# A change to a kernel

A Trainium2 kernel in raw Bass. Each change is traced through the code before it is run; then its result is given, and at the end why.

## The inputs

From the reference program:

~~~python
D_MODEL = 1024
BATCH = 1
SEQ = 512
DEPTH = 2
DEC_BATCH = 8
DEC_SEQ = 1
PAST_LEN = 4096
PAGE_SIZE = 128
N_BRANCH = 4
BR_WIDTH = D_MODEL // N_BRANCH
HEAD_DIM = 64
N_HEADS = BR_WIDTH // HEAD_DIM
RW_H = N_HEADS
RET_H = N_HEADS
GDN_H = N_HEADS
HG_H = N_HEADS
RW_LORA_W = D_MODEL // 16
RW_LORA_A = D_MODEL // 16
RW_LORA_G = D_MODEL // 8
RW_COLS = 3 * BR_WIDTH + RW_LORA_W + RW_LORA_A + RW_LORA_G
RW_GN_EPS = 64e-5
RET_COLS = 4 * BR_WIDTH
ROPE_BASE = 10000.0
GDN_CONV = 4
GDN_CONV_CH = 3 * BR_WIDTH
GDN_COLS = 4 * BR_WIDTH + 2 * GDN_H
HG_COLS = 4 * BR_WIDTH
GATE_COLS = N_BRANCH * D_MODEL
OFF_RET = RW_COLS
OFF_GDN = OFF_RET + RET_COLS
OFF_HG = OFF_GDN + GDN_COLS
OFF_GATE = OFF_HG + HG_COLS
IN_COLS = OFF_GATE + GATE_COLS
D_FF = ((8 * D_MODEL + 3 * 256 - 1) // (3 * 256)) * 256
CHUNK = 64
NORM_EPS = 1e-6
kernel_name = 'hybrid_rwkv7_retnet_gdn_hgrn2_step'
~~~

The reference program's inputs, by name, type and shape:

~~~text
x_prompt: float32 [1, 512, 1024]
x_sample: float32 [8, 1, 1024]
c_prompt: float32 [1, 1024]
c_sample: float32 [8, 1024]
state_rwkv: float32 [2, 8, 4, 64, 64]
state_rwkv_shift: float32 [2, 8, 1, 1024]
state_ret: float32 [2, 8, 4, 64, 64]
state_gdn: float32 [2, 8, 4, 64, 64]
state_gdn_conv: float32 [2, 8, 3, 768]
state_hgrn: float32 [2, 8, 4, 64, 64]
ada_w: float32 [2, 1024, 6144]
ada_b: float32 [2, 6144]
norm_mix_w: float32 [2, 1024]
w_in: float32 [2, 1024, 8200]
rw_mu: float32 [2, 1024]
rw_w0: float32 [2, 256]
rw_w2: float32 [2, 64, 256]
rw_a0: float32 [2, 256]
rw_a2: float32 [2, 64, 256]
rw_g2: float32 [2, 128, 256]
rw_k_k: float32 [2, 256]
rw_k_a: float32 [2, 256]
rw_r_k: float32 [2, 4, 64]
rw_ln_w: float32 [2, 256]
rw_ln_b: float32 [2, 256]
gdn_conv_w: float32 [2, 4, 768]
gdn_a_log: float32 [2, 4]
gdn_dt_bias: float32 [2, 4]
gdn_norm_w: float32 [2, 64]
hg_lb_logits: float32 [2, 256]
hg_norm_w: float32 [2, 256]
w_branch: float32 [2, 4, 256, 1024]
w_out: float32 [2, 1024, 1024]
norm_ffn_w: float32 [2, 1024]
w_gate_up: float32 [2, 1024, 5632]
w_down: float32 [2, 2816, 1024]
final_norm_w: float32 [1024]
~~~

## The kernel

This version passes the check below. Parts that the changes do not touch are left out, as marked.

~~~python
from contextlib import ExitStack
import numpy as np
import concourse.bass as bass
from concourse import mybir
F32 = mybir.dt.float32
F32R = mybir.dt.float32r
U8 = mybir.dt.uint8
ALU = mybir.AluOpType
ACT = mybir.ActivationFunctionType
AX_X = mybir.AxisListType.X
P128 = 128
D = 1024
KT = D // P128
SEQ, DEC = 512, 8
TT = SEQ + DEC
HALF = TT // 2
DEPTH = 2
# ... lines 18 to 24 left out
NMOD = 1 + DEC
RING = 4
LEVELS = 7
NSLOT = 8
HG, RW, GD, RT = range(4)
PLACE = {RW: 0, RT: 1, GD: 2, HG: 3}
NEXP = -float(np.exp(-0.5))
def columns(*named):
    at, out = 0, {}
    for name, n in named:
        out[name] = (at, n)
        at += n
    return out, at
PARAMS, NPARAM = columns(
# ... lines 39 to 41 left out
CONSTS, NCONST = columns(
    ("ident", 128), ("ones", 128), ("blocks", 128), ("rot", 128), ("row0", 128), ("row64", 128), ("incl", 128),
    ("strict", 128), ("i64", 64), ("sel", 256), ("ret_chunk", 8), ("ret_step", 16), ("eps", 1), ("gn_eps", 1),
    ("one", 1), ("zero", 1))
N_ROPE = 2 * TT
N_RET = 4 * CH + 2 * CH + 2 * CH
# ... lines 48 to 53 stand in the diff
PARTS = (("lo", "hi"), ("hi", "lo"), ("hi", "hi"))
PARTS_BESIDE = {HG: 4, RW: 2, GD: 0, RT: 2}
DIAGONAL = 5
BEFORE = {HG: [12, 8, 8, 8, 8], RW: [7, 11, 7, 12, 10, 10, 8, 8] + [5] * DIAGONAL,
          GD: [4, 4, 4, 4, 4, 6, 4, 4, 10, 8, 8, 4] + [5] * DIAGONAL,
          RT: [8, 4, 8]}
PAIR = {HG: [4] * (LEVELS + 1) + [4, 4], RW: [3, 3, 3, 3, 4, 4],
        GD: [4, 4, 3, 3, 4, 4], RT: [3, 3, 3]}
AFTER = {HG: [8, 4, 4, 4], RW: [8, 4, 4, 4, 4], GD: [8, 4, 4, 4], RT: [8, 4, 4, 4]}
IDLE = {n: BEFORE[n] + 2 * PAIR[n] + AFTER[n] for n in range(4)}
STAGES = {n: len(x) for n, x in IDLE.items()}
def plan_layer():
    def gates(n):
        return [("gate", n, m) for m in range(KT)]
    def project(n):
        return [("proj", n, m) for m in range(8)] + ([("beta", n, 0)] if n == GD else [])
    def with_modulation(n, tasks):
        m = N_ADA_FIRST + ADA_STEP * sum(PARTS_BESIDE[x] for x in range(n))
# ... lines 72 to 78 stand in the diff
    beside = {HG: project(RW), RW: gates(HG) + project(GD), GD: gates(RW) + project(RT), RT: gates(GD)}
    beside = {n: with_modulation(n, tasks) for n, tasks in beside.items()}
    plan = project(HG)
    for n in (HG, RW, GD, RT):
        tasks, stages, given, idle = beside[n], STAGES[n], 0, 0
        for i in range(stages):
            plan.append(("mix", n, i))
            idle += IDLE[n][i]
            now = int(len(tasks) * idle / sum(IDLE[n][:-1]) + 1e-9)
            plan += tasks[given:now]
# ... lines 89 to 107 stand in the diff
    def next(self, sem):
        self.n[sem.num] = self.n.get(sem.num, 0) + 1
        return self.n[sem.num]
def build(nc, xt, wall, wbranch, wsmall, params, lora, cond, consts, masks, rope, rettab, logits, fnorm, shift,
          convst, states, y_out, pst_out, sst_out, shift_out, conv_out, xsave):
    plan = plan_layer()
    ctx = ExitStack()
    with ctx:
        def sb(name, shape, dt=F32):
            return ctx.enter_context(nc.sbuf_tensor(name, shape, dt))
        n_ring, n_h, n_pj = RING * 8 * P128, KT * TT, 2 * 8 * TT
# ... lines 119 to 122 left out
        def placed(name, at, shape, dt=F32):
            return nc.alloc_sbuf_tensor_at(name, shape, dt, offset=region_base + 4 * at)
        ring = placed("ring", 0, [P128, RING, 8, P128])
        ring_lo = placed("ring_lo", 0, [P128, RING, 8, P128], F32R)
# ... lines 127 to 135 left out
        assert (2 * FT + 2) * TT <= n_arena + n_pj
        H_hi = sb("H_hi", [P128, KT, TT], F32R)
        w_hi = sb("w_hi", [P128, 2, 8, P128], F32R)
# ... lines 139 to 150 left out
        CS = sb("CS", [P128, (KT - 1) * NMOD + QUARTER])
        CSK = CS[:, 0:KT * NMOD].rearrange("p (k n) -> p k n", k=KT)
        PICK = sb("PICK", [P128, NMOD])
        MOD = sb("MOD", [P128, N_ADA, NMOD])
# ... lines 155 to 159 left out
        SHO = sb("SHO", [P128, 8, NMOD])
        CVI = sb("CVI", [P128, 6, 3, DEC])
        CVO = sb("CVO", [P128, 6, 3, NMOD])
# ... lines 163 to 174 left out
        WK = arena[:, 0:at_tok].rearrange("p (w t i) -> p w t i", w=NSLOT, t=2)
# ... lines 176 to 196 left out
        H_parts, MG_parts, AF_parts = ({"hi": a, "lo": b} for a, b in ((H_hi, H_lo), (MG_hi, MG_lo), (AF_hi, AF_lo)))
# ... lines 198 to 205 left out
        def half_of(lv):
            return slice(256 * (lv % 2), 256 * (lv % 2) + 256)
# ... lines 208 to 223 left out
        def di(i):
            return DI[:, i, :].rearrange("p (t b) -> p t b", t=2)
        def dib(i):
            return DI[:, i, :].unsqueeze(2).to_broadcast([P128, 16, HD])
        INV, INVT = (WK[:, 7].rearrange("p t i -> p (t i)")[:, a:a + 512].rearrange("p (u i) -> p u i", i=BLK)
                     for a in (0, 512))
# ... lines 230 to 235 stand in the diff
        def pj(n, j):
            return PJ[:, n % 2, 2 * j:2 * j + 2, :]
        layer_sems = {}
        for name in ["weights_used", "wb_loaded0", "wb_loaded1", "gemm_done", "evac0", "evac1", "gate_used", "gate_ready",
                     "mix_done_v", "mix_done_a", "operands_v", "operands_a", "for_scalar", "for_vector",
                     "vector_step", "scalar_step", "small_loaded", "state_free", "state_loaded", "store_ready",
                     "stored", "rope_loaded", "branch_ready", "x_ready", "rows_stored", "rows_ready",
                     "hi_made", "pool_step", "parts_ready", "beta_split", "x_saved"] + [f"x_loaded{i}" for i in range(KT // 2)
                     ] + [f"ring{i}" for i in range(RING)]:
            layer_sems[name] = ctx.enter_context(nc.semaphore(name))
        s = layer_sems
        weights_used, wb_loaded = s["weights_used"], [s["wb_loaded0"], s["wb_loaded1"]]
        gemm_done, evac = s["gemm_done"], [s["evac0"], s["evac1"]]
# ... lines 249 to 257 left out
        hi_made, pool_step, parts_ready, beta_split = s["hi_made"], s["pool_step"], s["parts_ready"], s["beta_split"]
        x_saved, x_loaded = s["x_saved"], [s[f"x_loaded{i}"] for i in range(KT // 2)]
        ring_full = [s[f"ring{i}"] for i in range(RING)]
        nums = sorted(x.num for x in s.values())
        assert nums == list(range(nums[0], nums[0] + len(nums)))
# ... lines 263 to 268 left out
        CG = WK[:, 1, 0, 0:KT * NMOD].rearrange("p (k n) -> p k n", k=KT)
        CI = WK[:, 2, 0, 0:KT * NMOD].rearrange("p (k n) -> p k n", k=KT)
        top, total = WK[:, 0, 0, 8:10], WK[:, 0, 0, 24:26]
        MKF = SCF[:, 0:(LEVELS + 1) * P128].rearrange("p (l i) -> p l i", l=LEVELS + 1)
        with nc.Block() as blk:
            @blk.sync
            def _(sp):
                for dst, src in ((X[:, :, :], xt), (CN[:, :], consts), (MKF, masks), (CI, cond),
                                 (LG, logits), (FN[:, :], fnorm)):
                    sp.dma_start(dst, src).then_inc(init_loaded, 16)
                sp.wait_ge(init_loaded, 96)
            @blk.vector
            def _(dve):
                count = Count()
                def step(ins):
                    ins.then_inc(init_step, 1)
                    dve.wait_ge(init_step, count.next(init_step))
# ... lines 286 to 290 left out
                for l in range(DEPTH):
                    step(dve.tensor_tensor(LE[:, l, :], LG[:, l, :], top, ALU.subtract))
                dve.wait_ge(init_act, 2)
                step(dve.tensor_copy(total, LE[:, 0, :]))
                for l in range(1, DEPTH):
                    step(dve.tensor_tensor(total, total, LE[:, l, :], ALU.add))
                step(dve.reciprocal(total, total))
                step(dve.memset(LB[:, 0, :], 0.0))
                step(dve.tensor_reduce(WK[:, 3, 0, 0:8].rearrange("p (h q) -> p q h", h=2),
                                       cst("ident").rearrange("p (q h x) -> p q h x", h=2, x=SBLK), AX_X, ALU.add))
                step(dve.tensor_reduce(HALVES[:, :], WK[:, 3, 0, 0:8].rearrange("p (h q) -> p h q", h=2), AX_X, ALU.add))
                for l in range(1, DEPTH):
                    step(dve.tensor_tensor(LE[:, l, :], LE[:, l, :], total, ALU.mult))
                    step(dve.tensor_tensor(LB[:, l, :], LB[:, l - 1, :], LE[:, l, :], ALU.add))
                step(dve.memset(CS[:, :], 0.0))
                step(dve.tensor_tensor(CSK, CI, CG, ALU.mult))
                step(dve.tensor_reduce(PICK[:, :], cst("ident").rearrange("p (c n) -> p n c", c=4)[:, 0:NMOD, :], AX_X, ALU.add))
            @blk.scalar
            def _(act):
# ... lines 310 to 314 left out
        with nc.Fori(0, DEPTH) as layer:
            blk_cm = nc.Block()
            blk = blk_cm.__enter__()
            def of_layer(x):
                return x[bass.ds(layer, 1)]
            last_use, wb_last, large_count, shared = [], [], 0, 0
            def within(n):
                return [(weights_used, shared + j + 1) for j in range(n)]
# ... lines 323 to 337 stand in the diff
                    large_count += 1
                    if m % 2:
                        wb_last.append(large_count)
            for _ in range(KT + 2 * FT):
                large_count += 1
                last_use.append((gemm_done, large_count))
            for i in range(FT):
                end = 8 * i + 8
                if end % FT:
                    shared += 1
                    last_use.append((weights_used, shared))
                else:
                    last_use.append((gemm_done, large_count + end // FT))
            splits = [(i, kind) for i, (kind, _) in enumerate(wall_tiles()) if kind != "ada"]
            consumer, at = [-1] * N_ADA_FIRST, []
            for x, (kind, n, m) in enumerate(plan):
# ... lines 354 to 363 stand in the diff
                products += 2 if kind == "gate" else kind != "mix"
                if kind == "gate" and n in (RW, GD):
# ... lines 366 to 372 stand in the diff
            def _(sp):
                for dst, src in ((PR[:, :], of_layer(params).rearrange("l p n -> (l p) n")),
                                 (LO[:, :, :], of_layer(lora).rearrange("l p k n -> (l p) k n")),
                                 (wsm[:, :, :], of_layer(wsmall).rearrange("l p k n -> (l p) k n")),
                                 (SHI[:, :, :], of_layer(shift).rearrange("l p k n -> (l p) k n")),
                                 (CVI[:, :, :, :], of_layer(convst).rearrange("l p k j n -> (l p) k j n"))):
# ... lines 379 to 388 stand in the diff
                    i += 1
                for kind, n, m in plan:
# ... lines 391 to 397 stand in the diff
                        load_tile(i)
                        i += 1
                    if kind == "gate" and m % 2:
                        if b >= 2:
                            sp.wait_ge(gemm_done, wb_last[b - 2])
                        sp.dma_start(WB[:, b % 2], wb_l[b]).then_inc(wb_loaded[b % 2], 16)
                        b += 1
                while i < N_WALL:
# ... lines 406 to 408 left out
            def _(pool):
                zero = cst("zero").unsqueeze(2).to_broadcast([P128, 8, P128])
                pool.wait_ge(small_loaded, 80)
                pool.tensor_tensor(wsm_hi[:, :, :], wsm[:, :, :], zero[:, :, 0:64], ALU.add).then_inc(beta_split, 1)
                pool.wait_ge(beta_split, 1)
                pool.tensor_tensor(wsm_lo[:, :, :], wsm[:, :, :], wsm_hi[:, :, :].bitcast(F32), ALU.subtract
                                   ).then_inc(beta_split, 1)
# ... lines 416 to 422 stand in the diff
                    wait_for_tile(pool, j)
                    hi = w_hi[:, j % 2]
                    if j in on_scalar:
# ... lines 426 to 435 stand in the diff
                used = [0, 0]
                def operands(most=FILL, sem=operands_v):
                    fill(most)
                    pe.wait_ge(sem, count.next(sem))
# ... lines 440 to 447 stand in the diff
                    if g >= 2:
                        pe.wait_ge(evac[g % 2], g // 2)
                    return gm[:, g % 2]
                def split_tile():
# ... lines 452 to 458 stand in the diff
                            ins = pe.matmul(out[:, hf, 0:HALF], w[a][:, k, :], src[b][:, k, HALF * hf:HALF * (hf + 1)],
                                            start=first and a == "lo", stop=last and a == b)
                            if last and (a, b, hf) == ("hi", "hi", 1):
# ... lines 462 to 472 stand in the diff
                    yield from large(H_parts, {"hi": wsm_hi, "lo": wsm_lo}, 64)
                def gate(n, m):
                    yield from large(H_parts)
                    if m == 0:
                        pe.wait_ge(branch_ready, count.next(branch_ready))
                    if m % 2 == 0:
                        pe.wait_ge(wb_loaded[m // 2 % 2], 16 * (2 * n + m // 4 + 1))
                    out = bank()
                    for hf in range(2):
                        for k in range(2):
                            ins = pe.matmul(out[:, hf, 0:HALF], WB[:, m // 2 % 2, m % 2, k, :],
                                            Y[:, k, HALF * hf:HALF * (hf + 1)], start=k == 0, stop=k == 1)
# ... lines 485 to 508 stand in the diff
                current = [None]
                begun, finished, due = [0], [0], [0]
                may_begin, mixed = [False], set()
                products_of = [2 if x[0] == "gate" else 1 for x in tasks]
                def begin():
                    kind, n, m = tasks[begun[0]]
# ... lines 515 to 521 stand in the diff
                            and sum(products_of[:i + 1]) <= sum(products_of[:due[0]]) + 2)
                def fill(most=FILL):
                    for _ in range(most):
                        if current[0] is None and may_start():
                            begin()
                        if current[0] is None:
                            break
                        if next(current[0], "end") == "end":
                            current[0] = None
                            finished[0] += 1
                def finish():
# ... lines 533 to 535 left out
                    if current[0] is None:
                        begin()
                    for _ in current[0]:
# ... lines 539 to 541 left out
                def h_tile(k):
                    pe.wait_ge(operands_v, count.next(operands_v))
# ... lines 544 to 562 left out
                def scores(j, cp, kk, qq):
                    for t in range(2):
                        for ci in range(2):
                            for e in range(2):
                                c = slice(CH * (2 * cp + ci), CH * (2 * cp + ci + 1))
                                r = slice(HD * e, HD * (e + 1))
# ... lines 569 to 572 left out
                def diagonal_scores(kk, qq):
                    for t in range(2):
                        for c in range(NC):
                            for b in range(CH // BLK):
                                for e in range(2):
                                    s = slice(CH * c + BLK * b, CH * c + BLK * (b + 1))
                                    r = slice(HD * e, HD * (e + 1))
# ... lines 580 to 583 left out
                def inverse(cp):
                    def blocks():
                        for u in range(8):
                            for a in (0, 2 * BLK):
                                yield u, u // 2 * NC + 2 * cp + u % 2, slice(a, a + BLK), slice(a + BLK, a + 2 * BLK)
# ... lines 589 to 601 left out
                    top, low = slice(0, 2 * BLK), slice(2 * BLK, 4 * BLK)
# ... lines 603 to 612 left out
                def chunk(n, c, qin, ain):
                    cs = slice(CH * c, CH * (c + 1))
# ... lines 615 to 632 left out
                    if c % 2:
                        pe.wait_ge(operands_a, count.next(operands_a))
# ... lines 635 to 676 left out
                def hgrn():
# ... lines 678 to 682 left out
                    to_tokens(0, pj(HG, 2))
                    to_tokens(1, WK[:, 3]).then_inc(mix_done_v, 1)
                    yield
                    for cp in range(2):
                        for lv in range(LEVELS + 1):
                            operands()
                            if lv == 0:
                                scores(lv % 2, cp, pj(HG, 1), pj(HG, 0)).then_inc(mix_done_v, 1)
# ... lines 691 to 693 left out
                        for ci in range(2):
                            chunk(HG, 2 * cp + ci, WK[:, 2], None)
                            yield
                    yield from samples(HG)
                    yield from rms_out()
                def rwkv():
# ... lines 700 to 721 left out
                    for _ in range(DIAGONAL):
# ... lines 723 to 744 left out
                def gdn():
                    for _ in range(6):
                        yield
                    for _ in range(2):
# ... lines 749 to 770 left out
                    for t in range(2):
                        for e in range(2):
                            for b in range(CH // BLK):
                                s = slice(BLK * b, BLK * (b + 1))
# ... lines 775 to 778 left out
                    for _ in range(DIAGONAL):
# ... lines 780 to 811 left out
                        for ci in range(2):
                            chunk(RT, 2 * cp + ci, WK[:, 2], None)
                            yield
                    yield from samples(RT)
                    yield from rms_out()
                pe.wait_ge(small_loaded, 80)
# ... lines 818 to 824 stand in the diff
                mixers = {HG: hgrn(), RW: rwkv(), GD: gdn(), RT: retention()}
                for kind, n, m in plan[1:]:
                    if kind == "mix":
                        next(mixers[n])
                        if m == STAGES[n] - 1:
                            mixed.add(n)
                    else:
                        finish()
                for m in range(KT):
                    for _ in large(MG_parts, due=None if m else (lambda k: pe.wait_ge(x_ready, k + 1))):
                        pass
                pe.wait_ge(operands_v, count.next(operands_v))
                feature_sums()
                for m in range(2 * FT):
                    for _ in large(H_parts, due=None if m else h_tile):
                        pass
                pe.wait_ge(x_ready, KT + 1)
                i, w = 0, None
                for m in range(KT):
                    out = bank()
# ... lines 845 to 850 stand in the diff
                                                AF_parts[b][:, f, HALF * hf:HALF * (hf + 1)],
                                                start=f == 0 and a == "lo", stop=f == FT - 1 and a == b)
                        if f == FT - 1:
                            ins.then_inc(gemm_done, 1)
                        elif i % 8 == 7:
                            ins.then_inc(weights_used, 1)
                        i += 1
            @blk.scalar
            def _(act):
                count = Count()
                g = [0]
                def step(ins, sem=scalar_step):
                    ins.then_inc(sem, 1)
                    act.wait_ge(sem, count.next(sem))
                def from_vector():
                    act.wait_ge(for_scalar, count.next(for_scalar))
                def products():
                    act.wait_ge(mix_done_a, count.next(mix_done_a))
                def rsqrt(out, src, scale, eps, sem=for_vector):
                    step(act.activation(out, src, ACT.Ln, scale=scale, bias=cst(eps)))
                    step(act.activation(out, out, ACT.Exp, scale=-0.5), sem)
                def large_done(columns=HALF):
                    g[0] += 1
                    act.wait_ge(gemm_done, g[0])
# ... lines 875 to 883 stand in the diff
                def norm(sh):
                    from_vector()
                    step(act.activation(H_hi[:, :, SEQ:TT], H[:, :, SEQ:TT], ACT.Copy), for_vector)
                    for k in range(KT):
                        from_vector()
                        step(act.activation(H_hi[:, k, 0:SEQ], H[:, k, 0:SEQ], ACT.Identity,
                                            bias=MOD[:, sh + k, 0:1]), for_vector)
                def round_weights():
                    while rounded[0] < len(splits) and rounded[0] not in on_scalar:
                        rounded[0] += 1
                    j = rounded[0]
# ... lines 895 to 901 stand in the diff
                                  ).then_inc(state_loaded, 16)
                def samples(n):
                    step(act.activation(mark[:, :], cst("one")[0:4], ACT.Copy), for_vector)
                    yield
                    act.wait_ge(store_ready, n + 1)
                    act.dma_start(of_layer(sst_out)[:, n].rearrange("l p b v -> (l p) b v"), SD).then_inc(stored, 16)
                    for e in range(2):
                        r = slice(HD * e, HD * e + HD)
# ... lines 910 to 915 left out
                def take_chunk(c, out):
                    products()
                    step(act.activation(out[:, :, CH * c:CH * (c + 1)],
                                        mx[:, 2, 0:256].rearrange("p (t i) -> p t i", t=2), ACT.Copy), operands_a)
                def inverse():
                    products()
                    for a, sem in ((BLK, scalar_step), (3 * BLK, operands_a)):
                        r = slice(a, a + BLK)
                        step(act.activation(PRODUCT[r, :, 0:BLK], mx[r, 0, 0:8 * BLK].rearrange("p (u i) -> p u i", u=8),
                                            ACT.Copy), sem)
                    yield
                    products()
                    r = slice(2 * BLK, 4 * BLK)
                    step(act.activation(PRODUCT[r, :, :], mx[r, 3, :].rearrange("p (u i) -> p u i", u=8), ACT.Copy),
                         operands_a)
                    yield
                def rms_out(n):
# ... lines 933 to 935 left out
                    dst = pj(n, 3) if n == HG else WK[:, 2]
# ... lines 937 to 939 left out
                def hgrn():
                    load_states(HG)
                    x = pj(HG, 1)
                    act.wait_ge(evac[0], (g[0] + 1) // 2)
                    act.wait_ge(evac[1], g[0] // 2)
                    step(act.activation(WK[:, 0], pj(HG, 0), ACT.Sigmoid))
# ... lines 946 to 972 left out
                    yield from samples(HG)
                    yield from rms_out(HG)
                def rwkv():
# ... lines 976 to 978 left out
                    step(act.activation(MT, units(cst("zero").to_broadcast([P128, P128])), ACT.Copy))
# ... lines 980 to 991 left out
                    step(act.activation(q4(WK[:, 2]), quad, ACT.Copy), for_vector)
# ... lines 993 to 1002 left out
                    p = slice(0, SEQ)
# ... lines 1004 to 1008 left out
                    for _ in range(DIAGONAL):
# ... lines 1010 to 1025 left out
                def gdn():
# ... lines 1027 to 1031 left out
                    for f in range(6):
                        step(act.activation(WK[:, f // 2, f % 2, :], PJ[:, 0, f, :], ACT.Copy, scale=par("conv_w", 18 + f)),
                             for_vector)
                    for _ in range(5):
# ... lines 1036 to 1040 left out
                    for _ in range(2):
# ... lines 1042 to 1052 left out
                    p = slice(0, SEQ)
# ... lines 1054 to 1061 left out
                    for _ in range(DIAGONAL):
# ... lines 1063 to 1076 left out
                def retention():
                    load_states(RT)
                    for _ in range(3):
# ... lines 1080 to 1083 left out
                            take_chunk(2 * cp + ci, WK[:, 6])
                            yield
                    yield from samples(RT)
                    yield from rms_out(RT)
                act.wait_ge(small_loaded, 80)
                step(act.activation(NA[:, :], par("a_log")[0:4], ACT.Exp), for_vector)
# ... lines 1090 to 1096 stand in the diff
                mixers = {HG: hgrn(), RW: rwkv(), GD: gdn(), RT: retention()}
                for x, (kind, n, m) in enumerate(plan):
# ... lines 1099 to 1105 stand in the diff
                        src, done = large_done()
                        act.activation(h2(PJ[:, n % 2, m, :]), src, ACT.Copy).then_inc(done, 1)
                    elif kind == "beta":
                        src, done = large_done()
                        act.activation(h2(AB[:, :]), src[0:64], ACT.Copy).then_inc(done, 1)
                    else:
                        src, done = large_done()
# ... lines 1113 to 1115 left out
                        act.activation(h2(GT[:, :]), src, ACT.Sigmoid).then_inc(done, 1)
                        g[0] += 1
                        if n == RT and m:
                            step(act.activation(MG_hi[:, m - 1, :], MG[:, m - 1, :], ACT.Copy), for_vector)
# ... lines 1120 to 1122 left out
                step(act.activation(MG_hi[:, KT - 1, :], MG[:, KT - 1, :], ACT.Copy), for_vector)
# ... lines 1124 to 1136 left out
                def round_inner(f):
                    taken_by_vector(before_ffn + 2 * f + 2)
                    step(act.activation(AF_hi[:, f, :], AT[:, f % 2, :], ACT.Copy), for_vector)
                for f in range(FT):
                    src, _ = large_done()
# ... lines 1142 to 1150 left out
                for _ in range(len(splits) - rounded[0]):
# ... lines 1152 to 1155 left out
            def _(dve):
                count = Count()
                g = [0]
                tt, ts, stt = dve.tensor_tensor, dve.tensor_scalar, dve.scalar_tensor_tensor
                MUL, ADD, SUB = ALU.mult, ALU.add, ALU.subtract
                p = slice(0, SEQ)
                def step(ins, sem=vector_step):
                    ins.then_inc(sem, 1)
                    dve.wait_ge(sem, count.next(sem))
                def issue(ins, sem=vector_step):
                    ins.then_inc(sem, 1)
                    count.next(sem)
                def from_scalar():
                    dve.wait_ge(for_vector, count.next(for_vector))
                def products():
                    dve.wait_ge(mix_done_v, count.next(mix_done_v))
                def large_done():
                    g[0] += 1
                    dve.wait_ge(gemm_done, g[0])
# ... lines 1175 to 1178 left out
                def projected(n):
# ... lines 1180 to 1183 left out
                    step(dve.memset(S[:, :, :], 0.0), state_free if n in (HG, RT) else vector_step)
                def norm(w, sc, sh):
                    a = MOD[:, sc:sc + KT, :]
                    step(stt(a, a, 1.0, par(w, 0, KT).unsqueeze(2).to_broadcast([P128, KT, NMOD]), ADD, MUL))
# ... lines 1188 to 1201 left out
                def cumulate(out, src):
                    for t in range(2):
                        for c in range(NC):
                            cs = slice(CH * c, CH * (c + 1))
# ... lines 1206 to 1257 left out
                def inverse(n, cp):
# ... lines 1259 to 1262 left out
                    for b in range(CH // BLK):
                        r = slice(BLK * b, BLK * (b + 1))
# ... lines 1265 to 1268 left out
                    for a in (0, 2 * BLK):
                        r = slice(a, a + BLK)
                        issue(ts(MT[r, :, a + BLK:a + 2 * BLK], mx[r, 1, 0:8 * BLK].rearrange("p (u i) -> p u i", u=8),
                                 -1.0, None, MUL))
                    r = slice(BLK, 2 * BLK)
# ... lines 1274 to 1277 left out
                    top, low = slice(0, 2 * BLK), slice(2 * BLK, 4 * BLK)
# ... lines 1279 to 1331 left out
                def free_y():
                    dve.wait_ge(gemm_done, g[0])
                def rms_out(n, out, weight):
# ... lines 1335 to 1338 left out
                    if n != HG:
                        step(tt(pj(n, 3), pj(n, 3), WK[:, 2], MUL))
                    free_y()
                    if weight is None:
# ... lines 1343 to 1361 left out
                def hgrn():
                    q, k, v = pj(HG, 0), pj(HG, 1), pj(HG, 2)
                    projected(HG)
# ... lines 1365 to 1394 left out
                    for cp in range(2):
                        cs = slice(256 * cp, 256 * (cp + 1))
# ... lines 1397 to 1411 left out
                        for ci in range(2):
                            chunk(HG, 2 * cp + ci)
                            yield
                    yield from samples(HG, WK[:, 3])
                    yield from rms_out(HG, WK[:, 3], "hg_norm")
# ... lines 1417 to 1632 left out
                def modulation(m0, n=ADA_STEP):
                    src, done = large_done()
                    taken(tt(MOD[:, m0:m0 + n, :], src[:, 0, 0:n * NMOD].rearrange("p (m n) -> p m n", n=NMOD),
                             par("ada_b", m0, n).unsqueeze(2).to_broadcast([P128, n, NMOD]), ADD), done)
# ... lines 1637 to 1639 left out
                def residual(m, at):
                    src, done = large_done()
                    x = X[:, m, :]
                    step(ts(h2(WR), src, MOD[:, at + m, 0:1], None, MUL))
                    step(tt(WR[:, SEQ:TT], src[:, 1, HALF - DEC:HALF], MOD[:, at + m, 1:], MUL))
                    taken(tt(x, x, WR, ADD), done)
# ... lines 1646 to 1659 left out
                for kind, m in first_modulation():
                    if kind == "turn":
# ... lines 1662 to 1665 left out
                mixers = {HG: hgrn(), RW: rwkv(), GD: gdn(), RT: retention()}
                for kind, n, m in plan:
                    if kind == "mix":
                        next(mixers[n])
                    elif kind == "turn":
                        modulation(m)
                    elif kind in ("proj", "beta", "ada"):
                        g[0] += 1
                    else:
                        g[0] += 1
                        dve.wait_ge(evac[(g[0] - 1) % 2], (g[0] + 1) // 2)
                        src, done = large_done()
                        if n == HG:
                            dve.wait_ge(x_saved, 16)
                            taken(tt(h2(MG[:, m, :]), src, h2(GT[:, :]), MUL), done)
                            step(dve.tensor_copy(NA[:, :], NA[:, :]), gate_used)
                        else:
                            taken(tt(h2(GT[:, :]), src, h2(GT[:, :]), MUL), done)
# ... lines 1684 to 1703 left out
                for f in range(FT):
                    src, done = large_done()
                    dve.wait_ge(gate_ready, f + 1)
                    taken(tt(h2(AT[:, f % 2, :]), src, h2(GT[:, :]), MUL), done)
                    if f:
                        split_inner(f - 1, vector_step)
                    src, done = large_done()
                    taken(tt(h2(AT[:, f % 2, :]), src, h2(AT[:, f % 2, :]), MUL), done)
# ... lines 1712 to 1716 left out
        with nc.Block() as blk:
            @blk.vector
            def _(dve):
# ... lines 1720 to 1722 left out
                for i, half in enumerate((4, 2, 1)):
                    dve.tensor_tensor(H[:, 0:half, :], H[:, 0:half, :], H[:, half:2 * half, :], ALU.add
# ... lines 1725 to 1732 left out
            def _(pe):
# ... lines 1734 to 1739 left out
            def _(act):
# ... lines 1741 to 1747 left out
            def _(sp):
                sp.wait_ge(final_y, KT)
                sp.dma_start(y_out, H[:, :, :]).then_inc(y_stored, 16)
                sp.wait_ge(y_stored, 16)
# ... lines 1752 to 1806 left out
def kernel(**inputs):
# ... lines 1808 to 1813 left out
    off = {RW: 0, RT: rw_cols, GD: rw_cols + 4 * R, HG: rw_cols + 8 * R + 8}
    off_gate = off[HG] + 4 * R
# ... lines 1816 to 1822 left out
    ada = a["ada_w"].reshape(DEPTH, KT // 2, 2, P128, N_ADA // ADA_STEP, N_COND).transpose(0, 4, 1, 3, 2, 5)
    ada = ada.reshape(DEPTH, N_ADA, P128, 8, P128)
# ... lines 1825 to 1829 left out
    wall = np.empty((DEPTH, N_WALL, P128, 8, P128), f)
    for i, (kind, m) in enumerate(wall_tiles()):
        wall[:, i] = {"ada": lambda: ada[:, m], "proj": lambda: by_mixer[m // 8][:, m % 8],
                      "gate": lambda: gates[m // 8][:, m % 8], "out": lambda: w_out[:, m],
                      "gu": lambda: gu[:, m // 2 + FT * (m % 2)], "down": lambda: down[:, m]}[kind]()
    wbranch = np.empty((DEPTH, 16, P128, 2, 2, P128), f)
    for n in (HG, RW, GD, RT):
# ... lines 1837 to 1842 left out
    def put(name, x):
        at, n = PARAMS[name]
        params[:, :, at:at + n] = x.reshape(DEPTH, n, P128).transpose(0, 2, 1)
    for name, key in (("norm_mix", "norm_mix_w"), ("norm_ffn", "norm_ffn_w"), ("ada_b", "ada_b"), ("mu", "rw_mu"),
                      ("w0", "rw_w0"), ("a0", "rw_a0"), ("k_k", "rw_k_k"), ("k_a", "rw_k_a"), ("r_k", "rw_r_k"),
                      ("ln_w", "rw_ln_w"), ("ln_b", "rw_ln_b"), ("conv_w", "gdn_conv_w"), ("hg_norm", "hg_norm_w")):
        put(name, a[key])
    put("gdn_norm", np.tile(a["gdn_norm_w"], (1, 4)))
    for name, key in (("a_log", "gdn_a_log"), ("dt_bias", "gdn_dt_bias")):
        params[:, 0:4, PARAMS[name][0]] = a[key]
# ... lines 1853 to 1859 left out
    st = {RW: "state_rwkv", RT: "state_ret", GD: "state_gdn", HG: "state_hgrn"}
# ... lines 1861 to 1871 left out
        args.append(nc.dram_tensor(name, x.shape, mybir.dt.from_np(x.dtype), kind="ExternalInput").ap())
    outs = [("y", (P128, KT, TT)), ("pst", (DEPTH, 4, P128, 2, HD)), ("sst", (DEPTH, 4, P128, 16, HD)),
            ("shift_new", (DEPTH, P128, 8, NMOD)), ("conv_new", (DEPTH, P128, 6, 3, NMOD))]
    for name, shape in outs:
        args.append(nc.dram_tensor(name, shape, F32, kind="ExternalOutput").ap())
# ... lines 1877 to 1884 left out
    sh = r["shift_new"].transpose(0, 3, 2, 1).reshape(DEPTH, NMOD, 1, D)
    cv = r["conv_new"].transpose(0, 4, 3, 2, 1).reshape(DEPTH, NMOD, 3, 6 * P128)
    return (y[None, 0:SEQ], y[SEQ:, None], pst[RW], sh[:, 0:1], pst[RT], pst[GD], cv[:, 0:1], pst[HG],
            sst[RW], sh[:, 1:], sst[RT], sst[GD], cv[:, 1:], sst[HG])
~~~

## The check

Each version is built for the chip and then run in the instruction-level simulator with its race detector on. The run must end, and the outputs must be finite and agree with the reference within bounds. A version can fail by a data race, a semaphore race, a deadlock, NaN or inf, wrong values, a read of memory that it has not written, or a refusal by the build. The simulator fills memory that was never written with NaN and refuses most reads of bytes that still belong to an earlier tile.

## Change 1, to the kernel above

~~~diff
--- before.py
+++ after.py
@@ -48,6 +48,7 @@
 N_ADA = 6 * KT
 N_ADA_FIRST = 2 * KT
 ADA_STEP = 4
+ADA_TILES = ADA_STEP // 2
 N_COND = ADA_STEP * P128
 QUARTER = P128 // 4
 FILL, FILL_SHORT, FILL_CHUNK = 30, 0, 8
@@ -72,7 +73,7 @@
         first = len(tasks) - 2 * PARTS_BESIDE[n]
         out = tasks[:first]
         for i in range(first, len(tasks), 2):
-            out += [("ada", n, m), tasks[i], ("turn", n, m), tasks[i + 1]]
+            out += [("ada", n, m), tasks[i], ("ada", n, m + ADA_TILES), tasks[i + 1], ("turn", n, m)]
             m += ADA_STEP
         return out
     assert N_ADA_FIRST + sum(PARTS_BESIDE.values()) * ADA_STEP == N_ADA
@@ -89,19 +90,40 @@
             given = now
     return plan + gates(RT)
 def first_modulation():
-    pairs = [(m, m + ADA_STEP) for m in range(0, N_ADA_FIRST, 2 * ADA_STEP)]
-    return [(kind, m) for pair in pairs for kind in ("ada", "turn") for m in pair]
+    out = []
+    for m in range(0, N_ADA_FIRST, 2 * ADA_STEP):
+        out += [("ada", m + j) for j in range(0, 2 * ADA_STEP, ADA_TILES)]
+        out += [("turn", m), ("turn", m + ADA_STEP)]
+    return out
 def wall_tiles():
     tiles = [("ada", m) for m in range(N_ADA_FIRST)]
     for kind, n, m in plan_layer():
         if kind == "ada":
-            tiles += [("ada", m + j) for j in range(ADA_STEP)]
+            tiles += [("ada", m + j) for j in range(ADA_TILES)]
         if kind in ("proj", "gate"):
             tiles.append((kind, n * 8 + m))
     tiles += [("out", m) for m in range(KT)]
     tiles += [("gu", 2 * f + j) for f in range(FT) for j in range(2)]
     return tiles + [("down", i) for i in range(FT)]
 N_WALL = len(wall_tiles())
+def loads():
+    tiles = wall_tiles()
+    order = list(range(N_WALL))
+    for i in range(ADA_TILES, N_WALL):
+        if tiles[i][0] != "ada" and tiles[i - 1][0] == "ada":
+            at = order.index(i)
+            order[at - ADA_TILES:at + 1] = [i] + order[at - ADA_TILES:at]
+    slot, turn, previous = {}, {}, {}
+    held, times = [None] * RING, [0] * RING
+    for i in order:
+        r = min(range(RING), key=lambda r: -1 if held[r] is None else held[r])
+        assert held[r] is None or held[r] < i and all(x is not None for x in held)
+        slot[i], previous[i] = r, held[r]
+        held[r] = i
+        times[r] += 1
+        turn[i] = times[r]
+    return order, slot, turn, previous
+LOADS, SLOT, TURN, PREVIOUS = loads()
 class Count:
     def __init__(self):
         self.n = {}
@@ -230,6 +252,7 @@
         COLUMNS = {n: WK[:, w].rearrange("p t i -> p (t i)") for n, w in ((RW, 5), (GD, 4))}
         DECAY = WK[:, 2].rearrange("p t i -> p (t i)")[:, 0:512].rearrange("p (u i) -> p u i", i=BLK)
         ROWS, COLS = SCF[:, 0:1024], SCF[:, 1024:2048]
+        AD_FIRST = [room[:, j, 0:N_COND] for room in (WK[:, 6], WK[:, 7]) for j in range(2)]
         AD = {n: [room[:, j, 0:N_COND] for j in range(2)] for n, room in
               ((HG, WK[:, 7]), (RW, PJ[:, 1, 0:2]), (GD, PJ[:, 0, 4:6]), (RT, WK[:, 4]))}
         i64b = cst("i64").unsqueeze(1).to_broadcast([P128, 16, HD])
@@ -323,15 +346,15 @@
             for kind, _ in first_modulation():
                 large_count += 1
                 if kind == "ada":
-                    last_use += within(ADA_STEP - 1) + [(gemm_done, large_count)]
-                    shared += ADA_STEP - 1
+                    last_use += within(ADA_TILES - 1) + [(gemm_done, large_count)]
+                    shared += ADA_TILES - 1
             for kind, n, m in plan:
                 if kind == "mix":
                     continue
                 large_count += 1
                 if kind == "ada":
-                    last_use += within(ADA_STEP - 1)
-                    shared += ADA_STEP - 1
+                    last_use += within(ADA_TILES - 1)
+                    shared += ADA_TILES - 1
                 if kind not in ("beta", "turn"):
                     last_use.append((gemm_done, large_count))
                 if kind == "gate":
@@ -354,10 +377,15 @@
                 if kind in ("proj", "gate"):
                     at.append(x)
                 if kind in ("proj", "gate", "ada"):
-                    consumer += [x] * (ADA_STEP if kind == "ada" else 1)
+                    consumer += [x] * (ADA_TILES if kind == "ada" else 1)
             mixing = len(at)
+            room_after, latest = {}, -1
+            for i in LOADS:
+                if PREVIOUS[i] is not None and PREVIOUS[i] < len(consumer):
+                    latest = max(latest, consumer[PREVIOUS[i]])
+                room_after[i] = latest
             on_scalar = {j for j, (i, _) in enumerate(splits)
-                         if j >= mixing + 2 or (j >= 2 and consumer[i - RING] <= at[j - 2])}
+                         if j >= mixing + 2 or (j >= 2 and room_after[i] <= at[j - 2])}
             rounds_after = {at[j - 2]: j in on_scalar for j in range(2, mixing + 2)}
             products, pool_sums = len(first_modulation()), {}
             for x, (kind, n, m) in enumerate(plan):
@@ -366,7 +394,7 @@
                     pool_sums[at.index(x)] = (m, products)
             def wait_for_tile(engine, j):
                 i = splits[j][0]
-                engine.wait_ge(ring_full[i % RING], 16 * (i // RING + 1))
+                engine.wait_ge(ring_full[SLOT[i]], 16 * TURN[i])
                 if j >= 2:
                     engine.wait_ge(*last_use[splits[j - 2][0]])
             @blk.sync
@@ -379,10 +407,14 @@
                     sp.dma_start(dst, src).then_inc(small_loaded, 16)
                 wall_l = of_layer(wall).rearrange("l n p k m -> (l n) p k m")
                 wb_l = of_layer(wbranch).rearrange("l n p j k m -> (l n) p j k m")
+                loaded = [0]
                 def load_tile(i):
-                    if i >= RING:
-                        sp.wait_ge(*last_use[i - RING])
-                    sp.dma_start(ring[:, i % RING], wall_l[i]).then_inc(ring_full[i % RING], 16)
+                    while i in LOADS[loaded[0]:]:
+                        x = LOADS[loaded[0]]
+                        loaded[0] += 1
+                        if PREVIOUS[x] is not None:
+                            sp.wait_ge(*last_use[PREVIOUS[x]])
+                        sp.dma_start(ring[:, SLOT[x]], wall_l[x]).then_inc(ring_full[SLOT[x]], 16)
                 i, b = 0, 0
                 for _ in range(N_ADA_FIRST):
                     load_tile(i)
@@ -391,7 +423,7 @@
                     if kind == "proj" and (n, m) == (HG, 4):
                         sp.dma_start(xsave, X[:, :, :]).then_inc(x_saved, 16)
                     if kind == "ada":
-                        for _ in range(ADA_STEP):
+                        for _ in range(ADA_TILES):
                             load_tile(i)
                             i += 1
                     if kind in ("proj", "gate"):
@@ -416,7 +448,7 @@
                 scalar_made = 0
                 for j, (i, _) in enumerate(splits):
                     for jx in range(max(0, j - 2), j):
-                        if jx in pool_sums and (jx == j - 2 or i - RING < len(consumer) and consumer[i - RING] > at[jx]):
+                        if jx in pool_sums and (jx == j - 2 or room_after[i] > at[jx]):
                             m, product = pool_sums.pop(jx)
                             pool.wait_ge(evac[(product - 1) % 2], (product + 1) // 2)
                             pool.tensor_tensor(MG[:, m, :], MG[:, m, :], GT[:, :], ALU.add).then_inc(gate_used, 1)
@@ -426,10 +458,11 @@
                         scalar_made += 1
                         pool.wait_ge(hi_made, scalar_made)
                     else:
-                        pool.tensor_tensor(hi, ring[:, i % RING], zero, ALU.add).then_inc(pool_step, 1)
+                        pool.tensor_tensor(hi, ring[:, SLOT[i]], zero, ALU.add).then_inc(pool_step, 1)
                         pool.wait_ge(pool_step, j + 1 - scalar_made)
-                    pool.tensor_tensor(ring_lo[:, i % RING], ring[:, i % RING], hi.bitcast(F32), ALU.subtract
-                                       ).then_inc(parts_ready, 1)
+                    for k in (slice(0, 4), slice(4, 8)):
+                        pool.tensor_tensor(ring_lo[:, SLOT[i], k], ring[:, SLOT[i], k], hi[:, k].bitcast(F32), ALU.subtract
+                                           ).then_inc(parts_ready, 1)
             @blk.tensor
             def _(pe):
                 count = Count()
@@ -440,8 +473,8 @@
                 def ring_tile():
                     i = used[0]
                     used[0] += 1
-                    pe.wait_ge(ring_full[i % RING], 16 * (i // RING + 1))
-                    return ring[:, i % RING]
+                    pe.wait_ge(ring_full[SLOT[i]], 16 * TURN[i])
+                    return ring[:, SLOT[i]]
                 def bank():
                     g = used[1]
                     used[1] += 1
@@ -452,7 +485,9 @@
                     i = used[0]
                     used[0] += 1
                     pe.wait_ge(parts_ready, count.next(parts_ready))
-                    return {"hi": w_hi[:, (count.n[parts_ready.num] - 1) % 2], "lo": ring_lo[:, i % RING]}
+                    return {"hi": w_hi[:, (count.n[parts_ready.num] - 1) // 2 % 2], "lo": ring_lo[:, SLOT[i]]}
+                def second_half():
+                    pe.wait_ge(parts_ready, count.next(parts_ready))
                 def split_product(out, w, src, k, first, last):
                     for a, b in PARTS:
                         for hf in range(2):
@@ -462,11 +497,14 @@
                                 ins.then_inc(gemm_done, 1)
                             yield ins
                 def large(src, w=None, rows=P128, due=None):
+                    halved = w is None
                     w = w or split_tile()
                     out = bank()
                     for k in range(KT):
                         if due:
                             due(k)
+                        if halved and k == 4:
+                            second_half()
                         yield from split_product(out[0:rows], w, src, k, k == 0, k == KT - 1)
                 def beta():
                     pe.wait_ge(beta_split, 2)
@@ -485,24 +523,26 @@
                             if (hf, k) == (1, 1):
                                 ins.then_inc(gemm_done, 1)
                             yield
-                def ada():
+                def ada(m):
+                    k0 = KT // 2 * (m // ADA_TILES % 2)
                     out = bank()
-                    for k in range(0, KT, 2):
+                    for k in range(0, KT // 2, 2):
                         w = ring_tile().rearrange("p (j a) m -> p j (a m)", j=2)
                         for j in range(2):
                             c = (k + j) % 4 * QUARTER
-                            ins = pe.matmul(out[c:c + QUARTER, 0, :], CS[:, NMOD * (k + j):NMOD * (k + j) + QUARTER], w[:, j, :], start=k + j < 4,
-                                            stop=k + j >= KT - 4)
+                            ins = pe.matmul(out[c:c + QUARTER, 0, :], CS[:, NMOD * (k0 + k + j):NMOD * (k0 + k + j) + QUARTER], w[:, j, :], start=True,
+                                            stop=True)
                             if j:
-                                ins.then_inc(gemm_done if k + j == KT - 1 else weights_used, 1)
-                            yield
-                            yield
-                def turn(n, m):
+                                ins.then_inc(gemm_done if k + j == KT // 2 - 1 else weights_used, 1)
+                            yield
+                            yield
+                def turn(rooms, m):
                     out = bank()
                     for j in range(ADA_STEP):
-                        ins = pe.matmul(out[:, 0, NMOD * j:NMOD * (j + 1)],
-                                        AD[n][m // ADA_STEP % 2][:, P128 * j:P128 * (j + 1)],
-                                        PICK[:, :], start=True, stop=True)
+                        for h in range(2):
+                            ins = pe.matmul(out[:, 0, NMOD * j:NMOD * (j + 1)],
+                                            rooms[(m // ADA_TILES + h) % len(rooms)][:, P128 * j:P128 * (j + 1)],
+                                            PICK[:, :], start=h == 0, stop=h == 1)
                         yield
                     ins.then_inc(gemm_done, 1)
                 tasks = [x for x in plan if x[0] != "mix"]
@@ -515,7 +555,7 @@
                     begun[0] += 1
                     first = begun[0] == 1
                     current[0] = {"proj": lambda: large(H_parts, due=h_tile if first else None), "beta": beta,
-                                  "gate": lambda: gate(n, m), "ada": ada, "turn": lambda: turn(n, m)}[kind]()
+                                  "gate": lambda: gate(n, m), "ada": lambda: ada(m), "turn": lambda: turn(AD[n], m)}[kind]()
                 def may_start():
                     i = begun[0]
                     return (i < len(tasks) and may_begin[0] and (tasks[i][0] != "gate" or tasks[i][1] in mixed)
@@ -818,7 +858,7 @@
                 pe.wait_ge(operands_v, count.next(operands_v))
                 feature_sums()
                 for kind, m in first_modulation():
-                    for _ in ada() if kind == "ada" else turn(HG, m):
+                    for _ in ada(m) if kind == "ada" else turn(AD_FIRST, m):
                         pass
                 finish()
                 may_begin[0] = True
@@ -845,6 +885,8 @@
                     for f in range(FT):
                         if i % 8 == 0:
                             w = split_tile()
+                        if i % 8 == 4:
+                            second_half()
                         for a, b in PARTS:
                             for hf in range(2):
                                 ins = pe.matmul(out[:, hf, 0:HALF], w[a][:, i % 8, :],
@@ -875,9 +917,9 @@
                     return gm[:, (g[0] - 1) % 2, :, 0:columns], evac[(g[0] - 1) % 2]
                 def skip():
                     g[0] += 1
-                def take_modulation(n, m):
+                def take_modulation(rooms, m):
                     src, done = large_done(N_COND)
-                    act.activation(AD[n][m // ADA_STEP % 2], src[:, 0, :], ACT.Copy).then_inc(done, 1)
+                    act.activation(rooms[m // ADA_TILES % len(rooms)], src[:, 0, :], ACT.Copy).then_inc(done, 1)
                 def root_mean_square():
                     products()
                     rsqrt(h2(GT[:, :]), mx[:, 0:2, 0:HALF], 1.0 / D, "eps")
@@ -895,7 +937,7 @@
                     rounded[0] += 1
                     if j < len(splits):
                         wait_for_tile(act, j)
-                        act.activation(w_hi[:, j % 2], ring[:, splits[j][0] % RING], ACT.Copy).then_inc(hi_made, 1)
+                        act.activation(w_hi[:, j % 2], ring[:, SLOT[splits[j][0]]], ACT.Copy).then_inc(hi_made, 1)
                 def load_states(n):
                     act.wait_ge(state_free, n + 1)
                     act.dma_start(SD, of_layer(states)[:, n].rearrange("l p b v -> (l p) b v")
@@ -1090,7 +1132,7 @@
                 step(act.activation(H[:, 4:, :], X[:, 4:, :], ACT.Square), for_vector)
                 root_mean_square()
                 for kind, m in first_modulation():
-                    take_modulation(HG, m) if kind == "ada" else skip()
+                    take_modulation(AD_FIRST, m) if kind == "ada" else skip()
                 norm(0)
                 rounded = [0]
                 gates = 0
@@ -1099,7 +1141,7 @@
                     if kind == "mix":
                         next(mixers[n])
                     elif kind == "ada":
-                        take_modulation(n, m)
+                        take_modulation(AD[n], m)
                     elif kind == "turn":
                         skip()
                     elif kind == "proj":
~~~

### Trace

1. The hunks in order.
- `ADA_TILES = ADA_STEP // 2` is 2.
- `with_modulation` emits ada(m), task, ada(m+2), task, turn(m).
- `first_modulation` gives four adas and two turns per eight columns; `wall_tiles` follows with two tiles per ada.
- `loads()` gives `LOADS, SLOT, TURN, PREVIOUS` for the four ring slots and `ring0..3`.
- `AD_FIRST` adds four rooms in WK 6 and 7.
- `last_use`, `consumer`, `room_after` and `on_scalar` are recounted.
- `wait_for_tile`, `load_tile`, `ring_tile`, `split_tile` and `round_weights` use the new slots.
- Pool writes `ring_lo` in two halves, with two `parts_ready` increments.
- `large` and the down loop call `second_half`.
- `ada(m)` uses half the contraction; `turn` sums two rooms; `take_modulation` picks among the rooms.

2. Ada arithmetic. The host transpose stores tile 4s+q with k = 2q, 2q+1. ada(0) reads tiles 0 and 1, and k0 = 4*(0//2%2) = 0. ada(2) reads tiles 2 and 3, and k0 = 4. Inside, k+j = 0,1,2,3 gives c = 0,32,64,96. All four quadrants of the bank are written, so the 128-row copy reads no stale row. Each matmul has `start=True` into its own quadrant. The Trainium skill's PSUM page puts the zero region at one bank times the written quadrants, so no quadrant clears another. The CS slice ends at 7*9+32 = 95, exactly the width of CS.

3. Turn. Does the second start destroy the first group's sum? For each j, h=0 starts and h=1 adds, then the next j starts in the same bank. The bits clear but the finished data stay, as the same page states. PICK selects p mod 32 = n, so the sum covers four quadrants times two rooms, eight k in all. The result is the same 9 columns per j that `modulation` reads.

4. Rooms in the first modulation. Adas 0,2,4,6 use rooms 0,1,2,3 of four; turn 0 reads 0 and 1, and turn 4 reads (2+h) = 2 and 3. The products are g = 0..3 for the adas, then 4 and 5. Is the copy of product 1 complete before turn g=4? The bank wait of g=3 is `evac[1] >= 1`, which is product 1, and g=4 waits `evac[0] >= 2`, products 0 and 2. Turn g=5 waits `evac[1] >= 2`, product 3. Ada 8 is g=6; its copy into room 0 waits `gemm_done >= 7`, past both turns, and the TensorE page has matmuls complete in program order. Closed.

5. Rooms in the plan. With projections the products are ada g, g+1, ada g+2, g+3, turn g+4; the turn's bank wait covers g+2. With gates the adas are g and g+3, the turn g+6, and the bank wait of g+5 covers g+3. With a projection and beta the count is as for projections. Rewriting a room waits for the gemm of a later ada, so the turn has read it. Indices m//2%2 are 0 and 1 for m a multiple of four.

6. Counts. Each ada gives one `weights_used` at k+j=1 and one `gemm_done` at 3, matching `within(ADA_TILES - 1)` and one gemm entry. Scalar `skip()` and vector `g[0] += 1` still cover every product. `products = len(first_modulation())` becomes 12, four adas and two turns twice.

7. Load order. Tile 16 is the first non-ada, so the order is ...,13,16,14,15,17. Held 10..13: 16 evicts 10, 14 evicts 11, 15 evicts 12, 17 evicts 13. In a middle pattern T=t, ada t+1,t+2, T=t+3, the order is t, t+3, t+1, t+2, t+6, t+4, t+5. Evictions are t-3, t-2, t-1 and then t, t+1, t+2. Each victim is the smallest held tile and every tile below it is already loaded, so PE can reach its last use. At the end there are no adas and the ring is plain. The assertion `held[r] < i` holds in each. `load_tile(14)` issues 16 and 14; `load_tile(16)` finds nothing left.

8. Can the WB loads close a cycle? For gates at t and t+3, WB is issued after t+1 and t+2 are loaded. These wait for t-2 and t-1, both used before gate t. `load_tile(t+4)`, which brings t+6, comes after WB. No cycle. A slot's semaphore has one load in flight, since reload waits for the previous tile's last use, which required its full load; 16*TURN is then exact.

9. Halved parts. Pool gives 2j+1 and 2j+2. `split_tile` has count 2j+1, so (2j)//2%2 = j%2, the `w_hi` buffer that Pool subtracted. `large` takes the second half at k=4, and beta passes w so takes none. FT is 22: 176 down steps make 22 tiles, each with i%8 == 0 and 4. Bytes of k 0..3 and 4..7 are disjoint, and the hi part is waited for before the first subtraction. Each core goes through its share in order, so the first instruction cannot complete after the second. Reload and reuse of w_hi wait for the tile's final gemm, which follows the second half.

10. Scalar rounding and Pool sums. For T = t+6 the victim is t, two splits back, so `room_after` equals at[j-2] and scalar rounds after it; scalar has passed that product's gemm. `latest` is a running maximum and covers loads queued ahead. A Pool sum of jx = j-1 before tile j needs that gate evacuated. PE may run two products past `due`, and an unfinished gate already uses two, so PE cannot be stuck on tile j while vector still mixes before gate j-1. No deadlock.

11. Changed timing of the room writes. The RW list grows from 21 to 23 tasks and its first ada has index 13. IDLE without the last is 158. 23*98/158 = 14.3, so the ada comes after stage 12; formerly 21*107/158 = 14.2, after stage 15. Is `PJ[:, 1, 0:2]`, columns 0:512, dead there? Stages 13..18 and 19..24 are the two equal pair passes. The old write of the first room, `PJ[:, 1, 0]`, already came before the second pass, and that room spans both passes' columns, so a read of it repeated in both would have met it. Reads in the last diagonal stage are in lines left out.

12. RT has 14 tasks for 12, first ada index 4. 14*20/54 = 5.2 puts it after stage 2; formerly 12*23/54 = 5.1, after stage 3. In stage 2 three tasks are due, gate 3 costs two products, so PE cannot begin the ada until its stage 2 work is issued. WK 4's users in stages 2 and 3 are left out; the pair passes repeat here too. HG starts at task 0 in both, after stage 0.

13. AD_FIRST in WK 6. The new copies precede the printed mixer starts, and vector waits for the turns before going on. The initial uses of WK 1, 2, 0 and 3 belong to an earlier Block. Other uses of WK 6 at the layer's start are not printed.

14. Weighing. Arithmetic, slots, turns, bank order and the halved semaphore all close. The riskiest access is the earlier room copy in RW and RT, a possible data race in left-out stage code; the nearest printed support is `rooms[m // ADA_TILES % len(rooms)]` written after `large_done`, with the two pair passes as in step 11. No printed line shows a conflict, so the forecast is a pass with that reserve.

Verdict before the run: it passes the check (chance of passing: 71 in 100).

### Result

The version passed the check. It also gave the right result on a Trainium2 chip.

## Why change 1 passed

A near version read memory that it had not written, or went out of bounds:

~~~text
RuntimeError: Attempt to read data for sbuf tensor ring_49 (id: 7) accessed memory that's potentially conflicting with
  - ring_lo_50 (line 146, 
~~~

From that version to this one:

~~~diff
--- before.py
+++ after.py
@@ -938,5 +938,5 @@
                     if j < len(splits):
                         wait_for_tile(act, j)
-                        act.activation(w_hi[:, j % 2], ring[:, splits[j][0] % RING], ACT.Copy).then_inc(hi_made, 1)
+                        act.activation(w_hi[:, j % 2], ring[:, SLOT[splits[j][0]]], ACT.Copy).then_inc(hi_made, 1)
                 def load_states(n):
                     act.wait_ge(state_free, n + 1)
~~~

`ring` and `ring_lo` are placed at the same offset, so a slot holds a full-precision tile until Pool overwrites it with the low part. `loads()` makes a tile's slot differ from its number modulo `RING`. Tile 16 evicts tile 10 and takes slot 2; tiles 14, 15 and 17 then take slots 3, 0 and 1, and tile 18 evicts tile 14 into slot 3.

Tile 18 is split j = 2, the first that Scalar may round: its `room_after` is -1, and `at[0]` is not below that. `wait_for_tile` waits on `ring_full[SLOT[i]]` and then on the last use of tile 16. The passing line reads `ring[:, SLOT[splits[j][0]]]`, slot 3, which that wait covers.

The near version waited on slot 3 but read `splits[j][0] % RING`, slot 2. There Pool had already put tile 16's low part. The message, a read of `ring_49` conflicting with `ring_lo_50`, fits. That tile 18 is the read concerned is likely, since the message names no reader.

The deciding rule comes from the code's aliasing and the message: loader, waits, Scalar, Pool and PE must all name one slot. On a chip the wrong slot would give wrong high parts (not run).

The trace in hindsight. Step 1 came nearest to the cause: it lists `round_weights` among the functions that use the new slots, but does not say what an old index there would read. Step 7, with the slot order and evictions, and step 9, with the halves, did not follow `round_weights` to its read of `ring`; step 10 tested only when Scalar rounds, not which slot it reads, and step 14 ranked the room copies as riskiest instead.

Steps 11, 12 and 13 rested on left-out mixer lines. The recounts stand: 23*98/158 = 14.3 against 21*107/158 = 14.2, and 14*20/54 = 5.2 against 12*23/54 = 5.1. The pass settles for the simulated run the doubts on the earlier copies into `PJ[:, 1, 0:2]`, `WK[:, 4]` and `WK[:, 6]`; the right result on the chip is a separate observation. The possible fault that step 14 named, a race on those rooms, was not reported in the passing version.

To carry over. When a ring's slot stops being the tile number modulo its depth, check every access on every engine, and its wait, for the new slot map, above all where a second tensor aliases the ring.
